# A change to a kernel

A Trainium2 kernel in raw Bass. Each change is traced through the code before it is run; then its result is given, and at the end why.

## The inputs

From the reference program:

~~~python
D_MODEL = 1024
BATCH = 1
SEQ = 256
DEPTH = 2
N_A_LAYERS = (DEPTH + 1) // 2
N_B_LAYERS = DEPTH // 2
DIFF_HEAD_DIM = 64
DIFF_V_DIM = 2 * DIFF_HEAD_DIM
DIFF_HEADS = D_MODEL // DIFF_V_DIM
MOBA_HEAD_DIM = 64
MOBA_HEADS = D_MODEL // MOBA_HEAD_DIM
MOBA_BLOCK = 256
MOBA_TOPK = 3
D_FF = 4 * D_MODEL
REL_BUCKETS = 32
REL_MAX_DIST = 128
REL_HEADS = 2 * DIFF_HEADS
Q_BLOCK = 128
DEEPNORM_ALPHA = (2 * DEPTH) ** 0.25
DEEPNORM_BETA = (8 * DEPTH) ** -0.25
LN_EPS = 1e-5
DEPTH_2 = 1
EPS = 1e-6
NEG_INF = -1e30
FORCE_SCORE = 1e9
ROPE_THETA = 500000.0
A_HEADS = 8
A_KV_HEADS = 2
A_HEAD_DIM = 64
A_ROPE_DIM = A_HEAD_DIM // 4
CMP_LEN = 32
CMP_STRIDE = 16
CMP_HIDDEN = 256
SLC_LEN = 64
SLC_TOPK = 16
WINDOW = 512
A_WIDTH = A_HEADS * A_HEAD_DIM
A_KV_WIDTH = A_KV_HEADS * A_HEAD_DIM
B_HEADS = 8
Q_LORA = 256
KV_LORA = 128
B_NOPE = 64
B_ROPE = 32
B_V = 64
B_QK = B_NOPE + B_ROPE
B_WIDTH = B_HEADS * B_V
MIX_WIDTH = A_WIDTH + B_WIDTH
IN_WIDTH = sum(IN_SIZES)
P_HEADS = 8
def setup_inputs(seed=0):
    out = dict(first_inputs(seed))
    for name, value in second_inputs(seed + 1).items():
        if name != "x":
            out[name + "_2"] = value
    return out
def setup_inputs(seed=0):
    import zlib
    import numpy as np
    out = dict(_drawn_inputs(seed))
    spreads = {}
    factors = {'lam_a': 8.0,
     'subln_a': 8.0,
     'norm1_gain_2': 3.508,
     'nsa_q_gain_2': 8.0,
     'nsa_kc_gain_2': 8.0,
     'nsa_ks_gain_2': 8.0,
     'nsa_kw_gain_2': 8.0,
     'mla_q_lora_gain_2': 8.0,
     'mla_kv_lora_gain_2': 6.851,
     'mla_q_gain_2': 8.0,
     'mla_k_gain_2': 8.0,
     'out_gain_a_2': 5.706,
     'out_gain_b_2': 5.029,
     'norm2_gain_2': 8.0,
     'peer_w_q_2': 5.319,
     'peer_sub_keys_2': 5.234,
     'peer_u_2': 5.833,
     'peer_v_2': 5.228}
    for name, (base, spread) in spreads.items():
        noise = np.random.default_rng([zlib.crc32(name.encode()), seed]).standard_normal(out[name].shape)
        drawn = base * np.exp(spread * noise) if base else spread * noise
        out[name] = __import__('jax').numpy.asarray(drawn.astype(out[name].dtype))
    for name, factor in factors.items():
        out[name] = (out[name] * factor).astype(out[name].dtype)
    return out
~~~

## The kernel

This version passes the check below. Parts that the changes do not touch are left out, as marked.

~~~python
from contextlib import ExitStack, contextmanager
import math
import numpy as np
import concourse.bass as bass
from concourse import mybir
F32 = mybir.dt.float32
F32R = mybir.dt.float32r
U32 = mybir.dt.uint32
I32 = mybir.dt.int32
ALU = mybir.AluOpType
ACT = mybir.ActivationFunctionType
X = mybir.AxisListType.X
P = 128
D = 1024
S = 256
NT = S // P
NB = D // P
HALF = 512
HEADS = 16
HD = 64
DFF = 4 * D
N_CHUNK = DFF // 256
ALPHA = 4 ** 0.25
LN_EPS = 1e-5
# ... lines 25 to 54 left out
def shape_constants():
# ... lines 56 to 59 left out
    seen = end[None, :] <= t[:, None]
    cmp_mask = np.full((P, 2, NT, 2, N_CMP), BIG)
    for g in range(2):
        for tile in range(NT):
            cmp_mask[:, g, tile, g, :] = np.where(seen[tile * P:(tile + 1) * P], 0.0, BIG)
    row_seen = seen.any(axis=1).reshape(NT, P).T
    count = np.broadcast_to(np.arange(TOPK), (P, TOPK))
# ... lines 67 to 71 left out
class Count:
    def __init__(self, engine):
        self.engine = engine
        self.seen, self.trip, self.per = {}, None, {}
    def skip(self, name, n=1):
        self.seen[name] = self.seen.get(name, 0) + n
    def take(self, name, n=1):
        self.skip(name, n)
        return self.seen[name] if self.trip is None else self.trip * self.per[name] + self.seen[name]
    @contextmanager
    def loop(self, trips, **per):
        before = dict(self.seen)
# ... lines 84 to 87 left out
        for name in self.seen:
            taken = self.seen[name] - before.get(name, 0)
            assert taken == per.get(name, 0), (name, taken)
            self.seen[name] += taken * (trips - 1)
# ... lines 92 to 97 left out
def build(nc, T, out):
    with ExitStack() as ctx:
        sems = {}
        def sem(name):
            if name not in sems:
                sems[name] = ctx.enter_context(nc.semaphore(name))
            return sems[name]
# ... lines 105 to 114 left out
        with ExitStack() as over:
# ... lines 116 to 118 left out
            act_low = split("act_low", [P, 2, HALF])
            act_sq = split("act_sq", [P, 2, HALF], F32)
# ... lines 121 to 124 left out
            act_high = split("act_high", [P, 2, HALF])
# ... lines 126 to 147 left out
        act = sb("act", [P, 2, HALF])
        relu = sb("relu", [P, 2, HALF])
# ... lines 150 to 160 left out
        bias = av[:, 0:HEADS * S].rearrange("p (m k) -> p m k", m=HEADS)
        tmp = av[:, HEADS * 384:HEADS * 384 + 2048].rearrange("p (t d) -> p t d", t=NT)
        bucket_sb = tmp[0:33, 0, 0:384]
        relb_sb = tmp[0:33, 0, 384:400]
        bias_rows = tmp[0:HEADS, 0, 512:896]
        small = sb("small", [P, 1952])
        small_at = [0]
        def piece(n):
            small_at[0] += n
            return small[:, small_at[0] - n:small_at[0]]
# ... lines 171 to 176 stand in the diff
        neg_half = piece(24 * NT)
        pos_i = sb("pos_i", [P, 3], I32)
        pos_f, freqs = piece(3), piece(24)
        angle, trig = piece(72), piece(144)
        cos, sin = trig[:, 0:72], trig[:, 72:144]
        gain_q, gain_ks, gain_kw, gain_kc = piece(64), piece(64), piece(64), piece(64)
        gain_mq, gain_mk, gain_cq, gain_ckv = piece(QK), piece(QK), piece(256), piece(128)
        cmp_posT = piece(16)
        cmp_w2 = piece(256).rearrange("p (a b n) -> p a b n", a=2, b=2)
        gates = piece(24 * NT)
        c_peak, c_total, c_share = piece(16), piece(16), piece(16)
# ... lines 188 to 208 left out
        ones, settled = piece(1), piece(1)
        gain1_turned, gain2_turned, query_eps = piece(8), piece(8), piece(2)
# ... lines 211 to 244 left out
        def bit(n, dt=F32):
# ... lines 246 to 248 left out
            return part if dt is F32 else part.bitcast(dt)
# ... lines 250 to 254 left out
        ps = [ctx.enter_context(nc.psum_tensor(f"ps{i}", [P, HALF], F32)) for i in range(8)]
        def rows(w, j, n=2):
            return w[j * n * P:(j + 1) * n * P, :].rearrange("(c p) n -> p c n", p=P)
        def cols(w, at, n=256):
# ... lines 259 to 266 left out
        def _(sp):
# ... lines 268 to 270 left out
            def chunk(dst, *srcs, landed=None):
                slot = turn[0] % 4
                turn[0] += 1
                load(ring, slot, f"ring{slot}", dst, *srcs, landed=landed and f"{landed}{slot}_landed")
            def load(where, slot, name, dst, *srcs, landed=None):
# ... lines 276 to 278 left out
                for n, src in enumerate(srcs):
                    sp.dma_start(dst(where[:, slot, :], n), src).then_inc(sem(landed or name + "_landed"), 16)
            def load_raw(slot, dst, src):
                load(ring, slot, f"ring{slot}", dst, src, landed=f"raw{slot}_landed")
# ... lines 283 to 368 left out
        def _(pe):
# ... lines 370 to 390 left out
            def project(b, part, reverse=False):
                pe.wait_ge(sem(f"qk_split{part}"), count.take(f"qk_split{part}"))
                if part == 1:
                    pe.sem_inc(sem(f"qk{b}_used"), 1)
# ... lines 395 to 401 left out
            def values():
                for c in range(NB):
# ... lines 404 to 406 left out
                    if c % 2:
                        pe.sem_inc(sem(f"ring{c // 2}_used"), 1)
# ... lines 409 to 431 left out
            def values_by_tile():
                turn_tile(h, 0)
                pe.wait_ge(sem("hT_split"), count.take("hT_split"))
                for c in range(4):
                    pe.wait_ge(sem(f"w{c % 2}_split"), count.take(f"w{c % 2}_split"))
                    if c % 2:
                        pe.sem_inc(sem(f"ring{c // 2}_used"), 1)
# ... lines 439 to 449 left out
                for c in range(4, NB):
                    pe.wait_ge(sem(f"w{c % 2}_split"), count.take(f"w{c % 2}_split"))
                    if c % 2:
                        pe.sem_inc(sem(f"ring{c // 2}_used"), 1)
# ... lines 454 to 505 left out
            def take_half(pair, half, slot):
                pe.wait_ge(sem(f"w{pair}_split"), count.take(f"w{pair}_split"))
                if half:
                    pe.sem_inc(sem(f"ring{slot}_used"), 1)
# ... lines 510 to 513 left out
            def split_natural():
# ... lines 515 to 533 left out
                pe.sem_inc(sem("w1_used"), 1)
# ... lines 535 to 561 left out
            def last_downs():
# ... lines 563 to 582 left out
                pe.sem_inc(sem("w1_used"), 1)
                pe.sem_inc(sem("mlp_done"), 1)
# ... lines 585 to 605 left out
            def key_scores(j):
                pe.wait_ge(sem("pq_ready"), count.take("pq_ready", 4))
                pe.sem_inc(sem(f"ring{PEER_SLOT}_used"), 1)
# ... lines 609 to 729 left out
            def peer():
# ... lines 731 to 733 left out
                pe.sem_inc(sem(f"ring{PEER_SLOT}_used"), 1)
# ... lines 735 to 756 left out
            def hybrid_attention():
# ... lines 758 to 765 left out
                def take_in(c, half):
                    name = w_in_names[c]
                    pe.wait_ge(sem(name + "_split"), count.take(name + "_split"))
                    if half:
                        pe.sem_inc(sem(f"ring{c % 4}_used"), 1)
# ... lines 771 to 788 left out
                pe.sem_inc(sem("w1_used"), 1)
# ... lines 790 to 820 left out
                count.skip("a_side_done", 4)
# ... lines 822 to 833 left out
                for slot in slots:
                    pe.sem_inc(sem(f"ring{slot}_used"), 1)
# ... lines 836 to 846 left out
                for c in range(NB):
                    for t in range(NT):
                        cols = slice((c % 2) * S + t * P, (c % 2) * S + t * P + P)
                        if c < 4:
                            last = pe.transpose(ps[c // 2][:, cols], nat[:, t, c * P:c * P + P], ident)
                        else:
                            key = nat[:, t, HALF + (c - 4) * HD:HALF + (c - 3) * HD]
# ... lines 854 to 922 left out
        def _(sc):
            count = Count(sc)
            def take_turned():
                for c in range(2, 4):
                    sc.wait_ge(sem("turned_a"), count.take("turned_a"))
                    sc.activation(hT[:, 2 * c:2 * c + 2, :], ps[4 + c][:, :].rearrange("p (c s) -> p c s", c=2), ACT.Copy)\
                        .then_inc(sem("hT_a"), 1)
            def take_tile(t):
                for c in range(2, 4):
                    sc.wait_ge(sem("turned_a"), count.take("turned_a"))
                    sc.activation(hT[:, 2 * c:2 * c + 2, t * P:(t + 1) * P],
                                  ps[(4, 0)[t] + c][:, 0:S].rearrange("p (c s) -> p c s", c=2), ACT.Copy)\
                        .then_inc(sem("hT_a"), 1)
            def take_turned_high(reverse=False):
                for c in range(4):
                    sc.wait_ge(sem("turned_s"), count.take("turned_s"))
                    dst, src = hT_high[:, 2 * c:2 * c + 2, :], ps[4 + c][:, :]
                    if reverse:
                        dst, src = spread(dst, (S, 2), (P, NT), (1, P)), tokens_reversed(src, (S, 2))
                    else:
                        src = src.rearrange("p (c s) -> p c s", c=2)
                    sc.activation(dst, src, ACT.Copy).then_inc(sem("hT_high"), 1)
            def split_high(slot, pair, free=None, width=2048):
# ... lines 946 to 948 left out
                for half in range(2):
                    part = slice(half * D, min((half + 1) * D, width))
                    sc.activation(w_split[pair][0][:, part], ring[:, slot, part], ACT.Copy)\
                        .then_inc(sem("w_high"), 1)
            def take_tile_high(t):
                for n in range(2):
                    sc.wait_ge(sem("turned_s"), count.take("turned_s"))
                    sc.activation(hT_high[:, 4 * n:4 * n + 4, t * P:(t + 1) * P],
                                  ps[4 + 2 * t + n][:, :].rearrange("p (c s) -> p c s", c=4), ACT.Copy)\
                        .then_inc(sem("hT_high"), 1)
            def v_high(layer, c, free=None):
                if c % 2 == 0:
                    sc.wait_ge(sem(f"raw{c // 2}_landed"), count.take(f"raw{c // 2}_landed", 16))
                if free:
                    sc.wait_ge(sem(free), count.take(free))
                sc.activation(v_parts[layer][c][0], ring[:, c // 2, (c % 2) * D:(c % 2 + 1) * D], ACT.Copy)\
                    .then_inc(sem("w_high"), 1)
            def qk_high(b, part):
                if part == 0:
# ... lines 968 to 994 stand in the diff
                    .then_inc(sem("squares_summed"), 1)
            def exps(b):
                for m in range(2):
                    for t, (a, z) in enumerate(((0, P), (P, 384))):
                        sc.wait_ge(sem("sco_ready"), count.take("sco_ready"))
                        sc.activation(prob[:, b, m, a:z], sco[:, b, m, a:z], ACT.Exp, bias=peak[:, b, m, t:t + 1],
                                      scale=-1.0, accum_out=total[:, b, m, t:t + 1]).then_inc(sem("probs_ready"), 1)
            def take_probT():
                sc.wait_ge(sem("probT_a_turned"), count.take("probT_a_turned"))
                sc.activation(probT[:, 1, :], ps[3][:, 0:384], ACT.Copy).then_inc(sem("probT_a"), 1)
            def take_projection(b, part):
                sc.wait_ge(sem("proj_ready"), count.take("proj_ready"))
                sc.activation(qkT[:, b, part, :], ps[4 + part][:, 0:S], ACT.Copy,
                              scale=-(HD ** -0.5) if part == 0 else 1.0).then_inc(sem("qkT_ready"), 1)
# ... lines 1009 to 1019 left out
            def attention_layer(first=False):
                if first:
                    sc.wait_ge(sem("bias_rows_ready"), count.take("bias_rows_ready"))
                    sc.activation(bias_rows, ps[0][0:HEADS, 0:384], ACT.Copy).then_inc(sem("bias_rows_set"), 1)
# ... lines 1024 to 1032 left out
                else:
                    v_high(1, 0)
                    v_high(1, 1)
                    layer_norm(meanwhile=lambda: v_high(1, 2), by_tile=True)
                    v_high(1, 3, "w1_used")
                    take_tile_high(1)
                    v_high(1, 4)
# ... lines 1040 to 1045 stand in the diff
                for k in range(2):
                    sc.wait_ge(sem("acc_ready"), count.take("acc_ready"))
                    sc.activation(val[:, 1, k * HALF:(k + 1) * HALF], ps[2 + k][:, :], ACT.Copy).then_inc(sem("val_a"), 1)
                take_projection(0, 0)
                qk_high(1, 0)
                take_projection(0, 1)
                qk_high(1, 1)
# ... lines 1053 to 1057 left out
            def final_split():
                sc.wait_ge(sem("raw3_landed"), count.take("raw3_landed", 16))
                for half in range(2):
                    sc.activation(final_high[half], ring[:, 3, half * D:(half + 1) * D], ACT.Copy).then_inc(sem("w_high"), 1)
            def out_and_mlp():
# ... lines 1063 to 1068 left out
                count.skip("acc_ready", 4)
# ... lines 1070 to 1072 left out
                def step(b, more=True, first=False):
# ... lines 1074 to 1076 left out
                        split_high(2 - 2 * b, 1, "up_ready")
                    else:
                        final_split()
                        sc.wait_ge(sem("up_ready"), count.take("up_ready"))
                    sc.activation(relu[:, b, :], ps[4 + b][:, :], ACT.Relu).then_inc(sem("relu_ready"), 1)
                    sc.wait_ge(sem("relu_ready"), count.take("relu_ready"))
                    sc.activation(act_high[:, b, :], relu[:, b, :], ACT.Square).then_inc(sem("act_high"), 1)
# ... lines 1084 to 1089 stand in the diff
                    step(0)
                step(1, more=False)
                count.skip("acc_ready", 4)
            def take_rows(t, bank):
                sc.wait_ge(sem("turned_a"), count.take("turned_a"))
                for c in range(4, NB):
                    last = sc.activation(hT_first[:, c, :] if t == 0 else hT[:, c, P:S], ps[bank][:, (c - 4) * P:(c - 3) * P],
                                         ACT.Copy, scale=gain2_turned[:, c:c + 1])
                last.then_inc(sem("hT_a"), 1)
            def first_queries(t, banks):
                for half in range(2):
                    sc.wait_ge(sem("peer_q_done"), count.take("peer_q_done"))
                    for dst, func in ((pq, ACT.Copy), (pq_sq, ACT.Square)):
                        sc.activation(dst[:, half * S + t * P:half * S + t * P + P], ps[banks[half]][:, 0:P], func)\
                            .then_inc(sem("pq_ready"), 1)
            def turned_high(n, bank):
                half, t = divmod(n, NT)
                sc.wait_ge(sem("turned_s"), count.take("turned_s"))
                sc.activation(hT_high[:, 4 * half:4 * half + 4, t * P:(t + 1) * P],
                              ps[bank][:, :].rearrange("p (c s) -> p c s", c=4), ACT.Copy).then_inc(sem("hT_high"), 1)
            def half_squares(n):
                half, t = divmod(n, NT)
                sc.wait_ge(sem("norm_due"), count.take("norm_due"))
                sc.activation(tmp[:, t, 0:HALF], nat[:, t, half * HALF:(half + 1) * HALF], ACT.Square,
                              accum_out=sq_sum[:, n:n + 1]).then_inc(sem("squares_summed"), 1)
            def out_and_first_choice():
# ... lines 1116 to 1122 left out
                sc.activation(keysT_first, ps[4][:, 0:2 * P], ACT.Copy).then_inc(sem("keysT_ready"), 1)
# ... lines 1124 to 1126 left out
                for n, bank in enumerate((4, 5, 0, 1)):
                    at = slice(2 * P + n * HALF, min(2 * P + (n + 1) * HALF, 2048))
                    sc.wait_ge(sem("keys_turned"), count.take("keys_turned"))
                    sc.activation(keysT[:, at], ps[bank][:, 0:at.stop - at.start], ACT.Copy).then_inc(sem("keysT_ready"), 1)
                square_sum(1)
                take_rows(1, 3)
                sc.activation(hT[:, :, 0:P], hT_first, ACT.Copy).then_inc(sem("keysT_ready"), 1)
                first_queries(1, (2, 3))
            def take_queries():
                for half in range(2):
                    sc.wait_ge(sem("peer_q_done"), count.take("peer_q_done"))
                    for dst, func in ((pq, ACT.Copy), (pq_sq, ACT.Square)):
                        sc.activation(dst[:, half * S:(half + 1) * S], ps[4 + half][:, 0:S], func)\
                            .then_inc(sem("pq_ready"), 1)
            def diagonals(t, ks, first=False):
                for k in ks:
                    if k >= N_DIAG or not first:
                        sc.wait_ge(sem("v_used"), count.take("v_used"))
                    sc.activation(diag[:, k % N_DIAG, :], ident, ACT.Copy, scale=weight[:, 16 * t + k:16 * t + k + 1])\
                        .then_inc(sem("diag_ready"), 1)
            def gates_of(t, scale=1.0):
                sc.wait_ge(sem("top_ready"), count.take("top_ready"))
                sc.activation(gate_w[:, 16 * t:16 * t + 16], top, ACT.Exp, bias=neg_top, scale=scale,
                              accum_out=mass[:, t:t + 1])\
# ... lines 1151 to 1172 left out
            def peer():
                gates_of(0, scale=ms_out[:, 0:1])
# ... lines 1175 to 1181 left out
            def hybrid_attention():
                sc.wait_ge(sem("reduced_ready"), count.take("reduced_ready"))
                sc.activation(trig, reduced, ACT.Sin).then_inc(sem("trig_ready"), 1)
                for k in range(4):
                    a = k * HALF
                    z = min(a + HALF, C_END)
# ... lines 1188 to 1190 left out
                    sc.activation(sq[:, 1, a:z], ps[4 + k][:, 0:z - a], ACT.Square, scale=ms_out[:, 45:46])\
                        .then_inc(sem("sq_a"), 1)
                    sc.activation(proj[:, 1, a:z], ps[4 + k][:, 0:z - a], ACT.Copy, scale=ms_out[:, 45:46])\
# ... lines 1194 to 1199 left out
                sc.activation(loraT[:, 0:2, :], ps[1][:, :].rearrange("p (c s) -> p c s", c=2), ACT.Copy)\
                    .then_inc(sem("loraT_ready"), 1)
                sc.wait_ge(sem("lora_turned"), count.take("lora_turned"))
                sc.activation(loraT[:, 2, :], ps[2][:, 0:S], ACT.Copy).then_inc(sem("loraT_ready"), 1)
                for t in range(NT):
                    sc.wait_ge(sem("a_side_done"), count.take("a_side_done"))
                    q = mq[:, t, :, :].rearrange("p h n -> p (h n)")
                    sc.activation(q[:, 0:HALF], ps[4 + 2 * t][:, :], ACT.Copy)
                    last = sc.activation(q[:, HALF:768], ps[5 + 2 * t][:, 0:256], ACT.Copy)
                last.then_inc(sem("mq_a"), 1)
                sc.wait_ge(sem("mq_a"), count.take("mq_a"))
                sc.activation(flat_sco, mq.rearrange("p t h n -> p (t h n)"), ACT.Square).then_inc(sem("sq_a"), 1)
                for t in range(NT):
                    sc.wait_ge(sem("a_side_done"), count.take("a_side_done"))
                    for n in range(2):
                        kv = ps[2 * t + n][:, :].rearrange("p (h n) -> p h n", n=P)
                        sc.activation(mk[:, t, 4 * n:4 * n + 4, 0:HD], kv[:, :, 0:HD], ACT.Copy)
                        sc.activation(val[:, t, n * 256:(n + 1) * 256].rearrange("p (h n) -> p h n", n=HD),
                                      kv[:, :, HD:P], ACT.Copy)
                    last = sc.activation(mk[:, t, :, HD:QK], spread(proj[:, t, C_KR:C_END], (0, MLA_HEADS), (1, 32)), ACT.Copy)
                last.then_inc(sem("mkv_a"), 1)
                sc.wait_ge(sem("mkv_a"), count.take("mkv_a"))
                sc.activation(flat_prob, mk.rearrange("p t h n -> p (t h n)"), ACT.Square).then_inc(sem("sq_a"), 1)
# ... lines 1223 to 1225 left out
                sc.activation(hidden.rearrange("p a b n -> p (a b n)"), ps[4][:, P:2 * P], ACT.Copy)\
                    .then_inc(sem("hidden_ready"), 1)
                for c in range(4):
                    sc.wait_ge(sem("turned_a"), count.take("turned_a"))
                    if c < 2:
                        last = sc.activation(hT[:, 2 * c:2 * c + 2, :], ps[c][:, :].rearrange("p (c s) -> p c s", c=2),
                                             ACT.Copy)
                    else:
                        for half in range(2):
                            last = sc.activation(hT[half * HD:half * HD + HD, 2 * c:2 * c + 2, :],
                                                 ps[c][0:HD, :].rearrange("p (c s) -> p c s", c=2), ACT.Copy)
# ... lines 1237 to 1239 left out
                for half in range(2):
                    last = sc.activation(kcT[half * HD:half * HD + HD, 30 * half:30 * half + 30],
                                         ps[5][half * HD:half * HD + HD, P:P + 30], ACT.Copy)
                last.then_inc(sem("kcT_ready"), 1)
                sc.wait_ge(sem("kc_ms_ready"), count.take("kc_ms_ready"))
                for n in range(4):
                    sc.activation(v_blocks[32 * n:32 * n + 30, n * HD:(n + 1) * HD], kcv[:, HD:2 * HD], ACT.Copy)
                def take_low_rank(n, bank):
                    sc.wait_ge(sem("m_turned_a"), count.take("m_turned_a"))
                    sc.activation((mqT, mkT)[n % 2][:, 2 * (n // 2):2 * (n // 2) + 2, :],
                                  ps[bank][0:QK, :].rearrange("p (h s) -> p h s", h=2), ACT.Copy).then_inc(sem("mT_a"), 1)
                sc.wait_ge(sem("c_sco_ready"), count.take("c_sco_ready"))
                sc.activation(c_prob, c_sco, ACT.Exp, scale=-1.0).then_inc(sem("c_prob_ready"), 1)
                exps(0)
                sc.wait_ge(sem("c_turned_a"), count.take("c_turned_a"))
                sc.activation(c_probT, ps[7][:, :], ACT.Copy).then_inc(sem("c_probT_a"), 1)
# ... lines 1256 to 1268 left out
            def in_high(c, free=None):
# ... lines 1270 to 1272 left out
                for a, z in ((0, D), (D, C_END)):
                    sc.activation(w_in_pairs[w_in_place[c]][0][:, a:z], ring[:, c % 4, a:z], ACT.Copy, scale=gain1_turned[:, c:c + 1])\
                        .then_inc(sem("w_high"), 1)
            out_and_mlp()
            count.skip("w0_used")
# ... lines 1278 to 1287 left out
            count.skip("w1_used")
# ... lines 1289 to 1294 left out
        def _(po):
# ... lines 1296 to 1298 left out
            po.memset(neg_half, -0.5).then_inc(sem("pool_cleared"), 1)
# ... lines 1300 to 1303 left out
            po.dma_start(bias, bass.AP(rel_rows.tensor, 0, [[1, P], [384, HEADS], [1, S]])).then_inc(sem("rel_rows_moved"), 16)
            po.wait_ge(sem("val_a"), count.take("val_a", 2))
            for s, (g, b, layer) in enumerate((("ln1_g", "ln1_b", 0), ("ln2_g", "ln2_b", 0), ("ln1_g", "ln1_b", 1),
                                               ("ln2_g", "ln2_b", 1))):
                po.dma_start(ln_gb[:, s, 0, :], to_partitions(T[g][layer])).then_inc(sem("ln_landed"), 16)
                po.dma_start(ln_gb[:, s, 1, :], to_partitions(T[b][layer])).then_inc(sem("ln_landed"), 16)
            def power(dst, src, ready, done):
                po.wait_ge(sem(ready), count.take(ready))
                po.tensor_tensor(dst, src, neg_half[:, 0:src.shape[-1]] if len(src.shape) == 2 else neg_half, ALU.pow)\
                    .then_inc(sem(done), 1)
# ... lines 1314 to 1322 stand in the diff
            po.wait_ge(sem("pool_cleared"), count.take("pool_cleared"))
            pos = T["positions_2"]
            loads = [(pos_i[:, 0:2], bass.AP(pos.tensor, 0, [[1, P], [P, NT]])),
                     (pos_i[0:15, 2:3], bass.AP(pos.tensor, 31, [[16, N_CMP], [1, 1]])),
                     (pos_i[15:30, 2:3], bass.AP(pos.tensor, 31, [[16, N_CMP], [1, 1]])),
                     (freqs, to_partitions(T["freqs"])), (gain_q, to_partitions(T["nsa_q_gain_2"][0])),
                     (gain_ks, to_partitions(T["nsa_ks_gain_2"][0])), (gain_kw, to_partitions(T["nsa_kw_gain_2"][0])),
# ... lines 1330 to 1339 left out
            for dst, src in loads:
                po.dma_start(dst, src, allow_slow_non_contiguous=True).then_inc(sem("small_landed"), 16)
# ... lines 1342 to 1344 left out
            for dst, src in ((wide_gain[:, 1, 0:HALF], "out_gain_a_2"),
                             (wide_gain[:, 1, HALF:D], "out_gain_b_2"), (wide_gain[:, 2, :], "norm2_gain_2")):
                po.dma_start(dst, to_partitions(T[src][0])).then_inc(sem("gains_landed"), 16)
            def rms(n, w):
                power(ms_out[:, n:n + w], ms_in[:, n:n + w], "ms_ready", "rms_ready")
            def wide_rms(t, at):
                po.wait_ge(sem("squares_summed"), count.take("squares_summed"))
                po.tensor_scalar(ms_in[:, at:at + 1], sq_sum[:, t:t + 1], 1.0 / D, EPS, ALU.mult, ALU.add)\
                    .then_inc(sem("mean_ready"), 1)
                power(ms_out[:, at:at + 1], ms_in[:, at:at + 1], "mean_ready", "rms_ready")
# ... lines 1355 to 1372 left out
            po.tensor_tensor(rstd[0:30, 0:1], var_eps[0:30, 0:1], neg_half[0:30, 0:1], ALU.pow)\
                .then_inc(sem("kc_rms_ready"), 1)
            rms(16, 16)
            def rope(x):
# ... lines 1377 to 1386 left out
                po.sem_inc(sem("mqk_ready"), 1)
            rope(mq)
            rope(mk)
            count.skip("x_landed", 32)
            count.skip("const_landed", 16)
            def split_out(j, slot, landed, between=lambda cc: None):
                po.wait_ge(sem(landed), count.take(landed, 16))
                for cc in range(2):
# ... lines 1395 to 1399 left out
                    po.sem_inc(sem("w0_split"), 1)
                    between(cc)
            def half_rms(n):
                po.wait_ge(sem("squares_summed"), count.take("squares_summed"))
                po.tensor_scalar(ms_in[:, n:n + 1], sq_sum[:, n:n + 1], 1.0 / HALF, EPS, ALU.mult, ALU.add)\
                    .then_inc(sem("mean_ready"), 1)
                power(ms_out[:, n:n + 1], ms_in[:, n:n + 1], "mean_ready", "rms_ready")
            def row_rms(t):
                po.wait_ge(sem("squares_summed"), count.take("squares_summed"))
                po.tensor_scalar(query_eps[:, t:t + 1], sq_sum[:, t:t + 1], EPS / D, EPS * EPS, ALU.mult, ALU.add)\
                    .then_inc(sem("mean_ready"), 1)
                po.tensor_scalar(ms_in[:, 4 + t:5 + t], sq_sum[:, t:t + 1], 1.0 / D, EPS, ALU.mult, ALU.add)\
                    .then_inc(sem("mean_ready"), 1)
                count.skip("mean_ready")
                power(ms_out[:, 4 + t:5 + t], ms_in[:, 4 + t:5 + t], "mean_ready", "rms_ready")
            po.wait_ge(sem("c_out"), count.take("c_out", 2))
            split_out(0, 2, "flow_landed")
            po.sem_inc(sem("ring2_used"), 1)
# ... lines 1418 to 1423 left out
            def alone():
                po.sem_inc(sem("gathers_due"), 1)
# ... lines 1426 to 1429 left out
            def unit(t, power_at=None):
                po.wait_ge(sem("experts_ready"), count.take("experts_ready"))
                alone()
                for k in range(TOPK):
# ... lines 1434 to 1436 left out
                    if k == power_at:
                        power(ms_out[:, 0:2], ms_in[:, 0:2], "ms_ready", "rms_ready")
            def first_unit():
# ... lines 1440 to 1443 left out
                power(ms_out[:, 0:1], ms_in[:, 0:1], "ms_ready", "rms_ready")
# ... lines 1445 to 1451 left out
                power(ms_out[:, 1:2], ms_in[:, 1:2], "ms_ready", "rms_ready")
# ... lines 1453 to 1464 left out
        def _(ve):
            count = Count(ve)
            def then(ins):
                ins.then_inc(sem("v_chain"), 1)
                ve.wait_ge(sem("v_chain"), count.take("v_chain"))
# ... lines 1470 to 1479 left out
            def take_turned_low(low=hT_low, reverse=False):
                for c in range(4):
                    ve.wait_ge(sem("hT_high"), count.take("hT_high"))
                    part = slice(2 * c, 2 * c + 2)
                    dst, src, high = low[:, part, :], ps[4 + c][:, :], hT_high[:, part, :].bitcast(F32)
                    if reverse:
                        dst, high = (spread(x, (S, 2), (P, NT), (1, P)) for x in (dst, high))
# ... lines 1487 to 1489 left out
                    ve.tensor_tensor(dst, src, high, ALU.subtract).then_inc(sem("hT_split"), 1)
            def split_low(slot, pair, width=2048):
                for half in range(2):
                    ve.wait_ge(sem("w_high"), count.take("w_high"))
                    part = slice(half * D, min((half + 1) * D, width))
# ... lines 1495 to 1497 left out
            def take_tile_low(t, low=hT_low):
                for n in range(2):
                    ve.wait_ge(sem("hT_high"), count.take("hT_high"))
                    part = slice(4 * n, 4 * n + 4)
# ... lines 1502 to 1518 left out
            def add_rel_bias(b, f):
                for m in range(2):
                    ve.wait_ge(sem("scores_ready"), count.take("scores_ready"))
                    table = bias[:, 2 * f + m, :]
# ... lines 1523 to 1528 left out
            def differential(f, b, meanwhile=lambda: None):
# ... lines 1530 to 1540 left out
                for t in range(NT):
                    then(ve.tensor_tensor_reduce(tmp[:, 1, t * P:(t + 1) * P], omap[:, t, :], omap[:, t, :], 1.0, 0.0,
                                                 ALU.mult, ALU.add, sq_sum[:, t:t + 1]))
                ve.tensor_scalar(ms_in[:, 0:2], sq_sum[:, 0:2], 1.0 / P, LN_EPS, ALU.mult, ALU.add)\
# ... lines 1545 to 1571 left out
            def attention_layer(finish):
                layer = 0 if finish is differential else 1
# ... lines 1574 to 1589 left out
                for k in range(2):
                    ve.wait_ge(sem("acc_ready"), count.take("acc_ready"))
                    ve.tensor_copy(val[:, 0, k * HALF:(k + 1) * HALF], ps[k][:, :]).then_inc(sem("val_v"), 1)
                count.skip("acc_ready", 2)
                qk_low(1, 0)
                qk_low(1, 1)
                if finish is differential:
# ... lines 1597 to 1600 left out
            def add_out(t):
                for k in range(2):
                    ve.wait_ge(sem("acc_ready"), count.take("acc_ready"))
                    part = h[:, t, k * HALF:(k + 1) * HALF]
                    then(ve.tensor_tensor(part, part, ps[2 * t + k][:, :], ALU.add))
                    ve.sem_inc(sem("h_ready"), 1)
                ve.sem_inc(sem("norm_due"), 1)
# ... lines 1608 to 1620 stand in the diff
            def scale(s, t):
                ve.wait_ge(sem("rstd_ready"), count.take("rstd_ready"))
                return ve.scalar_tensor_tensor(out=h[:, t, :], in0=nat[:, t, :], scalar=rstd[:, t:t + 1],
                                               in1=ln_gb[:, s, 1, :], op0=ALU.mult, op1=ALU.add)
            def layer_norm(s):
                if s == 0:
# ... lines 1627 to 1636 stand in the diff
                    scale(s, t).then_inc(sem("h_ready"), 1)
            def layer_norm_by_tile(s, meanwhile):
                residual(0, 0)
                residual(0, 1)
                mean(0)
                centre(s, 0)
# ... lines 1643 to 1651 stand in the diff
            def out_and_mlp(s):
                split_low(0, 0)
                split_low(1, 1)
                take_turned_low(reverse=True)
                split_low(2, 0)
                split_low(3, 1)
# ... lines 1658 to 1683 left out
            def rms_of(src, at, width, n_cols=1):
                for n in range(n_cols):
                    a = n * width
                    then(ve.tensor_tensor_reduce(tmp[:, 0, 0:width], src[:, a:a + width], src[:, a:a + width], 1.0, 0.0,
                                                 ALU.mult, ALU.add, sq_sum[:, at + n:at + n + 1]))
                ve.tensor_scalar(ms_in[:, at:at + n_cols], sq_sum[:, at:at + n_cols], 1.0 / width, EPS, ALU.mult,
# ... lines 1690 to 1711 left out
            def angles():
# ... lines 1713 to 1721 left out
                for bits in (2, 10, 18, None):
                    part = rest if bits is None else math.floor(rest * 2 ** bits) / 2 ** bits
# ... lines 1724 to 1729 left out
            def hybrid_attention():
                for k in range(4):
                    a = k * HALF
                    z = min(a + HALF, C_END)
# ... lines 1734 to 1741 left out
                ve.tensor_reduce(sq_sum[:, 24:26], sq[:, :, C_CQ:C_CKV], X, ALU.add)
                then(ve.tensor_reduce(sq_sum[:, 26:28], sq[:, :, C_CKV:C_KR], X, ALU.add))
                then(ve.tensor_scalar(ms_in[:, 24:26], sq_sum[:, 24:26], 1.0 / 256, EPS, ALU.mult, ALU.add))
                ve.tensor_scalar(ms_in[:, 26:28], sq_sum[:, 26:28], 1.0 / 128, EPS, ALU.mult, ALU.add)\
# ... lines 1746 to 1751 left out
                ve.sem_inc(sem("flow_x0_ready"), 2)
# ... lines 1753 to 1763 left out
                for t in range(NT):
                    ve.tensor_reduce(sq_sum[:, 12 * t:12 * t + 8], sq[:, t, C_Q:C_KC].rearrange("p (g d) -> p g d", d=HD),
                                     X, ALU.add)
                    last = ve.tensor_reduce(sq_sum[:, 12 * t + 8:12 * t + 12],
                                            spread(sq[:, t, C_KS:C_VS], (2 * P, 2), (HD, 2), (1, HD)), X, ALU.add)
                then(last)
                ve.tensor_scalar(ms_in[:, 0:24], sq_sum[:, 0:24], 1.0 / HD, EPS, ALU.mult, ALU.add)\
# ... lines 1771 to 1785 left out
                ve.sem_inc(sem("nat_ready"), 1)
                ve.sem_inc(sem("attention_done"), 1)
                def low_rank_mean(n):
                    ve.wait_ge(sem("sq_a"), count.take("sq_a"))
                    then(ve.tensor_reduce(sq_sum[:, 16 * n:16 * n + 16],
                                          (flat_sco, flat_prob)[n].rearrange("p (g d) -> p g d", d=QK), X, ALU.add))
                    ve.tensor_scalar(ms_in[:, 16 * n:16 * n + 16], sq_sum[:, 16 * n:16 * n + 16], 1.0 / QK, EPS,
# ... lines 1793 to 1854 left out
                def finish(u, b, tiles=range(NT)):
# ... lines 1856 to 1858 left out
                    for m in range(2):
                        for t in tiles:
                            src = ps[6 + b][:, (2 * m + t) * HD:(2 * m + t + 1) * HD]
                            at = (0 if u < 8 else HALF) + (2 * f + m) * HD
                            dst = nat[:, t, at:at + HD]
# ... lines 1864 to 1876 left out
                for u in range(2, 14):
# ... lines 1878 to 1885 left out
                    if u == 9:
                        ve.sem_inc(sem("norm_due"), 2)
# ... lines 1888 to 1898 left out
                for t in range(NT):
                    finish(11, 1, (t,))
                    ve.sem_inc(sem("norm_due"), 1)
# ... lines 1902 to 1922 left out
            def first_key_scores(t):
# ... lines 1924 to 1926 left out
                ve.sem_inc(sem("key_scores_taken"), 1)
            def first_eights(t):
                if t == 0:
# ... lines 1930 to 1935 left out
                    ve.sem_inc(sem("key_scores_taken"), 1)
# ... lines 1937 to 1986 left out
            def name_experts(t):
                then(ve.scalar_tensor_tensor(out=expert[:, 16 * t:16 * t + 16], in0=picked[:, 0:16],
                                             scalar=float(N_KEYS), in1=picked[:, 16:32], op0=ALU.mult, op1=ALU.add))
                ve.sem_inc(sem("experts_ready"), 1)
            def first_names(a, side):
# ... lines 1992 to 2010 left out
                ve.sem_inc(sem("experts_ready"), 1)
            def first_choice():
# ... lines 2013 to 2039 left out
                ve.sem_inc(sem("key_scores_taken"), 1)
# ... lines 2041 to 2125 left out
            def peer():
                ve.memset(zeros, 0.0)
                then(ve.memset(ones, 1.0))
                ve.sem_inc(sem("peer_set"), 1)
# ... lines 2130 to 2164 left out
            ve.sem_inc(sem("nat_ready"), 2)
            out_and_mlp(0)
            attention_layer(plain)
            ve.sem_inc(sem("nat_ready"), 2)
# ... lines 2169 to 2173 left out
            ve.sem_inc(sem("norm_due"), 2)
# ... lines 2175 to 2208 left out
~~~

## The check

Each version is built for the chip and then run in the instruction-level simulator with its race detector on. The run must end, and the outputs must be finite and agree with the reference within bounds. A version can fail by a data race, a semaphore race, a deadlock, NaN or inf, wrong values, a read of memory that it has not written, or a refusal by the build. The simulator fills memory that was never written with NaN and refuses most reads of bytes that still belong to an earlier tile. The race detector takes semaphore waits and drains, with what follows from them, as order. Queue order serves between TensorE's matmuls and transposes, except in the row-tile case below; on another engine it does not order a compute instruction's write after an earlier compute instruction's read, whatever the distance. It also counts as data races, when nothing orders them, two engines on one PSUM bank and 32-partition quadrant, reads included; two matmuls from different row tiles of one tiling mode into one bank and quadrant; and two Pool instructions in which different Q7 cores both read or both write the same 16 partitions, the cores being counted from each operand's start partition. A wait on an engine's compute instruction covers its earlier compute instructions. Most reads of SBUF or PSUM bytes last written under another tensor's name are refused, padding included.

## Change 1, to the kernel above

~~~diff
--- before.py
+++ after.py
@@ -171,6 +171,7 @@
         lam_in, lam_prod = tmp[:, 1, 0:256], tmp[:, 1, 256:320]
         lam_sum, lam_exp = piece(2), piece(3)
         part_sum, neg_mean, var_eps, rstd = piece(4), piece(2), piece(2), piece(2)
+        square_bias = piece(2)
         subln = piece(128)
         ms_in, ms_out = piece(24 * NT), piece(24 * NT)
         sq_sum = piece(24 * NT)
@@ -968,27 +969,19 @@
                     sc.wait_ge(sem(f"qk{b}_landed"), count.take(f"qk{b}_landed", 16))
                 sc.activation(qk_split[part][0][:, :], qkring[:, b, part * D:(part + 1) * D], ACT.Copy)\
                     .then_inc(sem("w_high"), 1)
-            def part_sums(t):
-                for k in range(2):
-                    sc.wait_ge(sem("norm_due"), count.take("norm_due"))
-                    at = slice(k * HALF, (k + 1) * HALF)
-                    sc.activation(tmp[:, t, at], h[:, t, at], ACT.Copy, accum_out=part_sum[:, 2 * t + k:2 * t + k + 1])\
-                        .then_inc(sem("part_summed"), 1)
             def centred_squares(t):
                 sc.wait_ge(sem("mean_known"), count.take("mean_known"))
-                sc.wait_ge(sem("part_summed"), count.seen["part_summed"])
-                sc.activation(tmp[:, t, :], h[:, t, :], ACT.Square, bias=neg_mean[:, t:t + 1], accum_out=sq_sum[:, t:t + 1])\
-                    .then_inc(sem("squares_summed"), 1)
+                sc.activation(tmp[:, t, :], h[:, t, :], ACT.Square, bias=square_bias[:, t:t + 1], scale=D ** -0.5,
+                              accum_out=sq_sum[:, t:t + 1]).then_inc(sem("squares_summed"), 1)
             def layer_norm(meanwhile=lambda: None, by_tile=False):
-                part_sums(0)
-                count.skip("part_summed", 2)
                 centred_squares(0)
                 meanwhile()
                 if by_tile:
                     take_tile_high(0)
-                part_sums(1)
-                count.skip("part_summed", 2)
                 centred_squares(1)
+            def grow_residual():
+                for t in range(NT):
+                    sc.activation(h[:, t, :], h[:, t, :], ACT.Copy, scale=ALPHA)
             def square_sum(t):
                 sc.wait_ge(sem("norm_due"), count.take("norm_due"))
                 sc.activation(tmp[:, t, :], h[:, t, :], ACT.Square, accum_out=sq_sum[:, t:t + 1])\
@@ -1040,6 +1033,7 @@
                     v_high(1, 5)
                     v_high(1, 6, "w1_used")
                     v_high(1, 7, "w0_used")
+                grow_residual()
                 for part in range(2):
                     qk_high(0, part)
                 count.skip("acc_ready", 2)
@@ -1084,6 +1078,7 @@
                     if more and not first:
                         split_high(2 * b + 1, 0, "w0_used")
                 step(0, first=True)
+                grow_residual()
                 with count.loop(N_CHUNK // 2 - 1, up_ready=2, relu_ready=2, w0_used=2, raw0_landed=16, raw1_landed=16,
                                 raw2_landed=16, raw3_landed=16):
                     step(1)
@@ -1314,9 +1309,8 @@
             def layer_norm(tiles=range(NT)):
                 for t in tiles:
                     po.wait_ge(sem("squares_summed"), count.take("squares_summed"))
-                    po.tensor_scalar(var_eps[:, t:t + 1], sq_sum[:, t:t + 1], 1.0 / D, LN_EPS, ALU.mult, ALU.add)\
-                        .then_inc(sem("mean_ready"), 1)
-                    power(rstd[:, t:t + 1], var_eps[:, t:t + 1], "mean_ready", "rstd_ready")
+                    po.scalar_tensor_tensor(out=rstd[:, t:t + 1], in0=sq_sum[:, t:t + 1], scalar=LN_EPS, in1=neg_half[:, 0:1],
+                                            op0=ALU.add, op1=ALU.pow).then_inc(sem("rstd_ready"), 1)
             with count.loop(8, ms_ready=1):
                 power(ms_out[:, 0:2], ms_in[:, 0:2], "ms_ready", "rms_ready")
             po.memset(pos_i[:, :], 0).then_inc(sem("pool_cleared"), 1)
@@ -1608,13 +1602,14 @@
             def residual(t, k):
                 ve.wait_ge(sem("acc_ready"), count.take("acc_ready"))
                 part = h[:, t, k * HALF:(k + 1) * HALF]
-                ve.scalar_tensor_tensor(out=part, in0=part, scalar=ALPHA, in1=ps[2 * t + k][:, :],
-                                        op0=ALU.mult, op1=ALU.add).then_inc(sem("norm_due"), 1)
+                then(ve.tensor_tensor_reduce(part, ps[2 * t + k][:, :], part, 1.0, 0.0, ALU.add, ALU.add,
+                                             part_sum[:, 2 * t + k:2 * t + k + 1]))
             def mean(t):
-                ve.wait_ge(sem("part_summed"), count.take("part_summed", 2))
-                then(ve.tensor_scalar(neg_mean[:, t:t + 1], part_sum[:, 2 * t:2 * t + 1],
-                                      part_sum[:, 2 * t + 1:2 * t + 2], -1.0 / D, ALU.add, ALU.mult))
-                ve.sem_inc(sem("mean_known"), 1)
+                for dst, n in ((square_bias, D ** 1.5), (neg_mean, D)):
+                    then(ve.tensor_scalar(dst[:, t:t + 1], part_sum[:, 2 * t:2 * t + 1],
+                                          part_sum[:, 2 * t + 1:2 * t + 2], -1.0 / n, ALU.add, ALU.mult))
+                    if dst is square_bias:
+                        ve.sem_inc(sem("mean_known"), 1)
             def centre(s, t):
                 then(ve.scalar_tensor_tensor(out=nat[:, t, :], in0=h[:, t, :], scalar=neg_mean[:, t:t + 1],
                                              in1=ln_gb[:, s, 0, :], op0=ALU.add, op1=ALU.mult))
@@ -1627,10 +1622,10 @@
                     ve.wait_ge(sem("ln_landed"), count.take("ln_landed", 128))
                 residual(0, 0)
                 residual(0, 1)
+                mean(0)
                 residual(1, 0)
-                mean(0)
+                centre(s, 0)
                 residual(1, 1)
-                centre(s, 0)
                 mean(1)
                 centre(s, 1)
                 for t in range(NT):
@@ -1643,9 +1638,9 @@
                 scale(s, 0).then_inc(sem("h_ready"), 1)
                 residual(1, 0)
                 residual(1, 1)
+                mean(1)
                 for part in meanwhile:
                     part()
-                mean(1)
                 centre(s, 1)
                 then(scale(s, 1))
                 ve.sem_inc(sem("h_ready"), 1)
~~~

### Trace

1. The hunks, in order.
   - `square_bias = piece(2)`: two more columns of `small`.
   - Scalar engine: `part_sums` goes, with its `norm_due` takes and `part_summed` increments. `centred_squares` now uses `square_bias` and `scale=D ** -0.5`. `grow_residual` rescales `h` in place with no increment.
   - `grow_residual()` is called before `qk_high(0, ...)`, and after `step(0, first=True)`.
   - Pool `layer_norm`: one `scalar_tensor_tensor` writes `rstd`; `var_eps` and a `mean_ready` pair go.
   - Vector `residual` becomes `tensor_tensor_reduce` into `h` and `part_sum`. `mean` writes `square_bias`, increments `mean_known`, then writes `neg_mean`.
   - `layer_norm` and `layer_norm_by_tile`: `mean` moves earlier.

2. Space in `small`. The printed pieces come to 15 up to `rstd`, 335 through `neg_half`, 1410 through `gain_ckv`, 1778 through the `c_` pieces, 1798 with `ones` to `query_eps`, counted without the new one. The limit is 1952 columns, and the change adds 8 bytes per partition. Lines 188 to 208 and 211 to 244 may hold further pieces, so the total cannot be formed. Left open as a small risk.

3. Arithmetic. Before, `h` became ALPHA*h + ps in `residual`. Now `h` is multiplied by ALPHA in `grow_residual` and `residual` adds ps. `part_sum` holds the sum over 512 columns, two per tile. `square_bias` = -(sum)/D^1.5 = -mean/sqrt(D). An ACTIVATE computes func(scale*in + bias), as the Trainium skill's ScalarE page states, so the square is (h - mean)^2/D and the accumulator is the variance. The Pool then forms (var + LN_EPS)^(-0.5), with `neg_half` at -0.5. This equals the old 1/D times the sum, plus eps, to the power. `neg_mean` is still -sum/D. Values agree.

4. Is every residual preceded by exactly one growth? The residuals follow the attention output and the MLP, in two layers: four in all. `attention_layer` runs twice and `out_and_mlp` has one call before its loop, so four growths. `add_out` serves the later layer and never used ALPHA. The count matches.

5. Does `grow_residual` overwrite `h` while the PE still transposes it? In layer 1 the scalar engine has gone through `take_tile_high(0)` and `take_tile_high(1)`, each waiting twice on `turned_s`. That is 2 tiles of 2 banks of 4 chunks, all 8 chunks. In layer 0 the corresponding calls are in lines 1024 to 1032, left out. In the MLP, the printed branches of `step` hold `split_high(2 - 2 * b, 1, "up_ready")` or a plain `up_ready` wait. An up projection contracts over all of hT, so the PE's transposes of `h` are finished. Printed cases are ordered.

6. Does it race with the scalar engine's own earlier read of `h` in `centred_squares`? Queue order would not settle a write after a read. The chain is `squares_summed` to the Pool, `rstd_ready` to the vector `scale`, `h_ready` to the PE, `turned_s` or `up_ready` back to the scalar engine. The vector engine's `centre` reads and `scale` writes lie on the same chain. Closed.

7. Does `residual` see the grown `h`, given that `grow_residual` increments nothing? In attention, the next scalar instructions are `qk_high(0, part)`, each incrementing `w_high`. The vector split waits `w_high`, the PE waits `qk_split`, and the output projection's `acc_ready` follows. A wait on a later scalar instruction covers the earlier two. In the MLP the growth precedes steps that increment `relu_ready` and `act_high`, which the later down projections need before `acc_ready`. Ordered.

8. Semaphore totals. Old `norm_due`: 4 increments and 4 takes per norm; both go, 16 and 16, so the later `square_sum` and `half_squares` targets shift with the increments. `part_summed`: all printed uses disappear. `mean_known`: one increment and one take per tile, unchanged. Pool `mean_ready`: one increment and one take per tile go together. `rstd_ready` stays at one per tile. Balanced, and each has its one incrementing engine as before.

9. The removed `part_summed` wait also ordered scalar writes of `tmp[:, t, :]`. Now `centred_squares` is the only scalar write there per norm. It waits `mean_known`, which follows `then(...)` on the vector engine and therefore all earlier vector use of `tmp`. Successive norms are separated by the chain of step 6. `part_sum` is written and read on the vector engine alone, each write closed by `then`.

10. `square_bias` reaches the scalar engine after its own `then`, and only then comes `ve.sem_inc(sem("mean_known"), 1)`. `h` for both halves is complete too, since `residual` uses `then`. `neg_mean` comes later, but only `centre` reads it, after another `then`. The next norm's write of `square_bias` follows the scalar read by way of `squares_summed`, `rstd_ready` and `scale`. Closed.

11. Pool: the removed wait on its own `mean_ready` also placed earlier Pool work behind it, the `neg_half` memset included. Is `neg_half` still ordered? `power` in `count.loop(8, ms_ready=1)` reads it before any `layer_norm` call, waiting only on the vector engine's `ms_ready`, and the printed `pool_cleared` wait follows. The read at that point is ordered in the passing version without `mean_ready`, so the later read inherits that. `sq_sum` comes through `squares_summed`. The `rstd` write follows the previous `scale` reads through the vector chain, `mean_known` and `squares_summed`. No different cores touch one another's partitions: both inputs and the output start at partition 0.

12. Operand legality. `tensor_tensor_reduce` has one PSUM input and one SBUF input, within the VectorE limit of one from PSUM in the Trainium skill's PSUM page. Output in place has equal pattern, element for element. The argument order matches the `omap` use. On the Pool, no operand is in PSUM; the Trainium skill does not say whether GpSimd takes `scalar_tensor_tensor`, and pow was already used there. This leaves a small build doubt.

13. Deadlock in the by-tile form: the vector engine does `mean(1)`, then `meanwhile`, then `centre(s, 1)`. The scalar engine does `centred_squares(0)`, `v_high(1, 2)`, `take_tile_high(0)`, `centred_squares(1)`. `mean(1)` needs only `acc_ready`, and the scalar instructions that `meanwhile` could need precede `centred_squares(1)`. Moving `mean` earlier only releases waits. In the plain form, `mean(0)` needs only both `residual(0, *)`. No cycle.

14. Weighing. The riskiest new access is the unsignalled in-place write of `h`, closed before by `turned_s` and `up_ready`, and after by `w_high` or `act_high` leading to `acc_ready`. What remains is unprinted: the `small` total, layer 0's scalar lines, the Pool instruction's acceptance. The forecast is a pass.

Verdict before the run: it passes the check (chance of passing: 81 in 100).

### Result

The version was refused by the build.

~~~text
ValueError: I-5194: Engine Pool is invalid for TensorScalarPtr instruction. Must be DVE. A scalar_tensor_tensor runs only on the Vector engine (DVE), and the compiler refuses the program. Use nc.vector.scalar_tensor_tensor
  line 2201, in kernel: build(nc, dram, out)
  line 1289, in build: @block.gpsimd
  line 1336, in _: layer_norm()
  line 1312, in layer_norm: po.scalar_tensor_tensor(out=rstd[:, t:t + 1], in0=sq_sum[:, t:t + 1], scalar=LN_EPS, in1=neg_half[:, 0:1],
~~~

## Trying a fix

The build refuses `po.scalar_tensor_tensor` in the Pool's `layer_norm`, reached from line 1336 and written at line 1312: this instruction, named TensorScalarPtr in the message, runs only on the Vector engine. Change 1 set it off by folding the addition of `LN_EPS` and the power with `neg_half` into that one call; step 12 had left only a doubt there. The repair can add `LN_EPS` and raise to the power with instructions the Pool already uses, and order the second after the first. `tensor_scalar` into `var_eps`, then `power`, does so through `mean_ready`. `scalar=D ** -0.5` is not involved; the scalar engine's `scale=D ** -0.5` already divides by `D`, so the first factor is 1.0, not 1.0 / D. The other printed `scalar_tensor_tensor` calls are on `ve`.

~~~diff
--- before.py
+++ after.py
@@ -1310,6 +1310,7 @@
                 for t in tiles:
                     po.wait_ge(sem("squares_summed"), count.take("squares_summed"))
-                    po.scalar_tensor_tensor(out=rstd[:, t:t + 1], in0=sq_sum[:, t:t + 1], scalar=LN_EPS, in1=neg_half[:, 0:1],
-                                            op0=ALU.add, op1=ALU.pow).then_inc(sem("rstd_ready"), 1)
+                    po.tensor_scalar(var_eps[:, t:t + 1], sq_sum[:, t:t + 1], 1.0, LN_EPS, ALU.mult, ALU.add)\
+                        .then_inc(sem("mean_ready"), 1)
+                    power(rstd[:, t:t + 1], var_eps[:, t:t + 1], "mean_ready", "rstd_ready")
             with count.loop(8, ms_ready=1):
                 power(ms_out[:, 0:2], ms_in[:, 0:2], "ms_ready", "rms_ready")
~~~

Both Pool instructions stood in the passing version with the same operands, so the build should accept them. `mean_ready` regains one increment and one take per tile, and `rstd_ready` keeps one increment. `var_eps` is still allocated, so no space is added. The refusal could have hidden a fault elsewhere: the two columns of `square_bias`, or the unsignalled write of `h` in `grow_residual` against left-out lines. The printed chains look ordered, so a pass is likely. Chance of passing: 84 in 100.

The patched version passed the check.

The pass confirms that the build takes both Pool instructions and that the change's other hunks, `square_bias` and `grow_residual` included, hold under the check; the patched version was not run on a chip. The patch cures the fault and gives up only the one-instruction form. Two slips: the cause's "`scalar=D ** -0.5`" stands nowhere, the code has `scale=D ** -0.5`; and not "with the same operands", since `1.0 / D` became `1.0`.

## Why change 1 failed

The deciding rule is that a `scalar_tensor_tensor` may be issued only on the Vector engine, whatever its operands and ALU operations; it comes from the build's message. Before the change the Pool's `layer_norm` kept to it by using two instructions that Pool takes: `tensor_scalar` into `var_eps`, then the `tensor_tensor` with `ALU.pow` inside `power`.

On a chip. The build refuses this version, so no program exists and nothing reaches a chip.

The trace in hindsight. Step 12 went wrong. It reached the deciding instruction, noted that "pow was already used there", and left "a small build doubt". The use of pow showed only that Pool takes the ALU operation in a `tensor_tensor`, not that it takes another instruction. In the printed code every other `scalar_tensor_tensor` is issued as `ve.`, while Pool adds and scales with `tensor_scalar` and raises to a power with a separate `tensor_tensor` in `power`. That split made the new call the first of its kind in the printed Pool code and deserved the main weight; it hints at the rule without proving it.

Step 11 weighed the order of `neg_half` and the Q7 cores for an instruction that the build does not accept. The arithmetic of step 3 holds: the patched version keeps the division by D on the scalar engine and passes.

To carry over. When a change gives Pool an instruction that it did not issue before, by fusing two or by moving one there, check that this instruction itself is allowed on Pool: `scalar_tensor_tensor` is Vector-only by the message, even where Pool already runs the same ALU operation in a `tensor_tensor`.
